# A change to a kernel

A Trainium2 kernel in Tile. Each change is traced through the code before it is run; then its result is given, and at the end why.

## The inputs

From the reference program:

~~~python
D_MODEL = 1024
BATCH = 1
SEQ = 256
DEPTH = 4
N_MIXERS = 3
HD = 64
H_MIX = 12
H_MEM = 4
MIX_W = H_MIX * HD
MEM_W = H_MEM * HD
N_MEM = 256
D_FF = 2816
ROPE_THETA = 10000.0
EPS = 1e-6
NEG = -1e30
FORCE = 1e9
RET_H = 6
RET_DK = 64
RET_DV = 128
RET_CHUNK = 128
DSA_H = 12
IDX_H = 8
IDX_D = 64
DSA_TOPK_MAX = 256
Q_BLK = 128
NSA_H = 12
NSA_G = 4
CMP_L = 32
CMP_S = 16
SLC_L = 64
SLC_N_MAX = 16
WIN = 512
SLC_Q_BLK = 16
N_A = (DEPTH + 2) // 3
N_B = (DEPTH + 1) // 3
N_C = DEPTH // 3
RET_SIZES = [RET_H * RET_DK, RET_H * RET_DK, RET_H * RET_DV, RET_H * RET_DV, MEM_W]
DSA_SIZES = [DSA_H * HD, HD, HD, IDX_H * IDX_D, IDX_D, IDX_H, MEM_W]
NSA_SIZES = [NSA_H * HD] + [NSA_G * HD] * 6 + [NSA_H * 3, MEM_W]
RET_COLS = sum(RET_SIZES)
DSA_COLS = sum(DSA_SIZES)
NSA_COLS = sum(NSA_SIZES)
kernel_name = 'hybrid_interleaved_retention_dsa_nsa_macaron'
_drawn_inputs = setup_inputs
def setup_inputs(seed: int = 0) -> dict:
    key = jax.random.key(seed)
    ks = jax.random.split(key, 24)
    f32 = jnp.float32
    def nrm(k, shape, fan_in):
        return jax.random.normal(k, shape, f32) * (fan_in ** -0.5)
    def gain(k, shape):
        return 1.0 + 0.05 * jax.random.normal(k, shape, f32)
    return {
        'x': jax.random.normal(ks[0], (BATCH, SEQ, D_MODEL), f32),
        'mem': jax.random.normal(ks[1], (BATCH, N_MEM, D_MODEL), f32),
        'ffn_norm': gain(ks[2], (DEPTH, 2, D_MODEL)),
        'ffn_w_gate': nrm(ks[3], (DEPTH, 2, D_MODEL, D_FF), D_MODEL),
        'ffn_w_up': nrm(ks[4], (DEPTH, 2, D_MODEL, D_FF), D_MODEL),
        'ffn_w_down': nrm(ks[5], (DEPTH, 2, D_FF, D_MODEL), D_FF),
        'mix_norm': gain(ks[6], (DEPTH, D_MODEL)),
        'w_out': nrm(ks[7], (DEPTH, MIX_W + MEM_W, D_MODEL), MIX_W + MEM_W),
        'mem_norm': gain(ks[8], (DEPTH, D_MODEL)),
        'mem_w_kv': nrm(ks[9], (DEPTH, D_MODEL, 2 * MEM_W), D_MODEL),
        'mem_qn': gain(ks[10], (DEPTH, HD)),
        'mem_kn': gain(ks[11], (DEPTH, HD)),
        'ret_w_in': nrm(ks[12], (N_A, D_MODEL, RET_COLS), D_MODEL),
        'dsa_w_in': nrm(ks[13], (N_B, D_MODEL, DSA_COLS), D_MODEL),
        'dsa_qn': gain(ks[14], (N_B, HD)),
        'dsa_kn': gain(ks[15], (N_B, HD)),
        'nsa_w_in': nrm(ks[16], (N_C, D_MODEL, NSA_COLS), D_MODEL),
        'nsa_qn': gain(ks[17], (N_C, HD)),
        'nsa_kn': gain(ks[18], (N_C, 3, HD)),
        'nsa_cmp_pos_k': 0.1 * jax.random.normal(ks[19], (N_C, CMP_L, HD), f32),
        'nsa_cmp_pos_v': 0.1 * jax.random.normal(ks[20], (N_C, CMP_L, HD), f32),
        'nsa_cmp_wk': nrm(ks[21], (N_C, CMP_L, HD, HD), CMP_L * HD),
        'nsa_cmp_wv': nrm(ks[22], (N_C, CMP_L, HD, HD), CMP_L * HD),
    }
def setup_inputs(seed=0):
    import zlib
    import numpy as np
    out = dict(_drawn_inputs(seed))
    spreads = {}
    factors = {'mem_norm': 4.438,
     'mem_qn': 5.937,
     'mem_kn': 6.04,
     'dsa_qn': 5.957,
     'dsa_kn': 6.41,
     'nsa_qn': 6.382,
     'nsa_kn': 6.835,
     'nsa_cmp_pos_k': 5.347}
    for name, (base, spread) in spreads.items():
        noise = np.random.default_rng([zlib.crc32(name.encode()), seed]).standard_normal(out[name].shape)
        drawn = base * np.exp(spread * noise) if base else spread * noise
        out[name] = __import__('jax').numpy.asarray(drawn.astype(out[name].dtype))
    for name, factor in factors.items():
        out[name] = (out[name] * factor).astype(out[name].dtype)
    return out
~~~

## The kernel

This version passes the check below. Parts that the changes do not touch are left out, as marked.

~~~python
from contextlib import ExitStack
import numpy as np
import concourse.bass as bass
import concourse.tile as tile
from concourse import mybir
F32 = mybir.dt.float32
F32R = mybir.dt.float32r
BF = mybir.dt.bfloat16
AF = mybir.ActivationFunctionType
OP = mybir.AluOpType
AX = mybir.AxisListType
PSUM = bass.MemoryType.PSUM
DEPTH = 4
NEG = -1.0e30
GONE = -3.0e38
EPS = 1e-6
FFN_ORDER = [("g", 0), ("g", 1), ("g", 2), ("g", 3), ("d", 0), ("g", 4), ("g", 5), ("d", 1),
             ("g", 6), ("g", 7), ("d", 2), ("g", 8), ("g", 9), ("d", 3), ("g", 10), ("d", 5), ("d", 4)]
C_CS, C_TRI, C_GI, C_DK, C_CM, C_ANY, C_CCS, C_BM = 0, 256, 384, 390, 396, 524, 525, 653
C_N = 657
B_ID, B_NEG, B_TRI, B_CMP = 0, 128, 256, 512
B_N = 542
def constants():
    f = np.zeros((128, C_N), np.float32)
    inv = np.float32(10000.0) ** (-np.arange(32, dtype=np.float32) / np.float32(32))
    def cs(pos):
        ang = (pos.astype(np.float32)[:, None] * inv[None, :]).astype(np.float64)
        c, s = np.cos(ang), np.sin(ang)
        return np.concatenate([c, c, -s, s], axis=1)
# ... lines 30 to 33 left out
    f[:60, C_BM:C_BM + 4] = np.tile(np.arange(4), 15)[:, None] == np.arange(4)
# ... lines 35 to 43 left out
    b[:, B_TRI + 128:B_TRI + 256] = p[None, :] > p[:, None]
    for t in range(2):
        b[:, B_CMP + 15 * t:B_CMP + 15 * t + 15] = (31 + 16 * np.arange(15))[None, :] > (p + 128 * t)[:, None]
    return f, b.astype(mybir.dt.np(BF))
HALVES = 9
WAIT = {"rq": 2, "rk": 3, "mq": 1, "dq": 1, "ik": 3, "dk": 4, "iq": 1, "nk": 3, "h": 2, "mkv": 4, "m0": 2, "m1": 1,
        "z": 1, "ck": 3, "cv": 4, "g": 1}
FLIP, BACK = (9, 9, 9), 8
RATE = [1, 1]
BOTH = 0
JRATE = 2
CMPAT, MEMAT = (0, 1), (1.5, 1.5)
KEYS = ((0, 2), (1, 3))
TURNS = [(1.7, [6, 7]), (2.8, [0, 1, 2]), (9, [3, 4, 5])]
WARM = 9
A1, A2, A4 = 12, 13, 9
BANKS = {"A": ("A", 4), "B": ("B", 2), "C": ("C", 2)}
CHUNK_DECAY = [float(np.exp(128 * np.log(1.0 - 2.0 ** (-5.0 - h)))) for h in range(6)]
class Net:
    def __init__(self, ctx, tc, a, layers):
        self.tc, self.nc, self.a = tc, tc.nc, a
        self.layers = layers
        def pool(name, **k):
            return ctx.enter_context(tc.tile_pool(name=name, bufs=1, **k))
        self.cp, self.wp, self.ap, self.sp = pool("const"), pool("weights"), pool("act"), pool("small")
        self.ps = pool("psum", space=PSUM)
        self.units, self.raw, self.parts = [], {}, {}
        self.n_fetch = self.n_split = 0
        self.seq, self.due, self.queue, self.rate, self.memkv = [], [], [[], []], [1, 1], {}
        self.ticks = 0
        self.joint, self.open = [], []
        self.st, self.splits = [{}, {}], []
        self.plan()
    def t4(self, shape, name, dt=F32):
        return self.ap.tile(shape, dt, name=name, tag="a4", bufs=A4)
    def t2(self, shape, name, dt=F32):
        return self.ap.tile(shape, dt, name=name, tag="a2", bufs=A2)
    def t1(self, shape, name, dt=F32):
        return self.ap.tile(shape, dt, name=name, tag="a1", bufs=A1)
    def ts(self, n, name):
        if n <= 16:
            return self.sp.tile([128, n], F32, name=name, tag="s16", bufs=40)
        return self.sp.tile([128, n], F32, name=name, tag="s60", bufs=5)
    def bank(self, name, kind):
        tag, bufs = BANKS[kind]
        return self.ps.tile([128, 512], F32, name=name, tag=tag, bufs=bufs)
    def pA(self, name):
        return [self.bank(f"{name}{b}", "A") for b in range(2)]
    def pB(self, name):
        return self.bank(name, "B")
    def pC(self, name):
        return self.bank(name, "C").rearrange("p (a b) -> p a b", a=4)
    def plan(self):
        a = self.a
        def ffn(i, j):
            for kind, u in FFN_ORDER:
                if kind == "g":
                    self.units.append(("w", [a["gu"][i, j, u, 0], a["gu"][i, j, u, 1]], None))
                elif u < 5:
                    self.units.append(("w", [a["dn"][i, j, 2 * u], a["dn"][i, j, 2 * u + 1]], None))
                else:
                    self.units.append(("w", [a["dn"][i, j, 10]], None))
        def memory(i):
            self.units.append(("w", [a["memT"]], None))
            self.units.append(("w", [a["mkv"][i, 0], a["mkv"][i, 1]], i))
            self.seq.append((len(self.units) - 2, 2))
        def both(n, first=0):
            self.seq += [(n, first), (n, 1 - first)]
# ... lines 112 to 138 left out
    def fetch(self):
# ... lines 140 to 144 left out
        for ap in self.units[u][1]:
            n = ap.shape[1]
            r = self.wp.tile([128, n], F32, name="raw", tag="raw", bufs=3)
# ... lines 148 to 153 left out
    def split(self):
# ... lines 155 to 160 left out
        def quarter(b, r, q):
            n = r.shape[1]
            hi = self.wp.tile([128, n // 2], F32R, name="hi", tag="hi", bufs=HALVES)
            lo = self.wp.tile([128, n // 2], F32R, name="lo", tag="lo", bufs=HALVES)
# ... lines 165 to 176 left out
        for b, r in enumerate(self.raw.pop(u)):
            for q in range(2):
                self.splits.append((u, lambda b=b, r=r, q=q: quarter(b, r, q)))
    def split_some(self, n, upto=-1):
        while self.splits and (n > 0 or self.splits[0][0] <= upto):
            self.splits.pop(0)[1]()
            n -= 1
    def advance(self):
        self.fetch()
        self.split()
    def mm3(self, out, ah, al, bh, bl, start, stop):
        mm = self.nc.tensor.matmul
        mm(out, ah, bh, start=start, stop=False)
        mm(out, ah, bl, start=False, stop=False)
        mm(out, al, bh, start=False, stop=stop)
    def project(self, out, s, u, order=range(8)):
        pr = self.parts[u]
        n = pr[0][0].shape[1] // 2
        order = list(order)
        for i, k in enumerate(order):
            wh, wl = pr[k // 2]
            c = slice(k % 2 * n, k % 2 * n + n)
            self.mm3(out[:, :n], s[0][:, k], s[1][:, k], wh[:, c], wl[:, c], i == 0, i == len(order) - 1)
            if i == 3:
                self.tick()
        return n
    def tick(self):
        due, self.due = self.due, []
        for n, fn in due:
            if n <= 1:
                fn()
            else:
                self.due.append((n - 1, fn))
        self.split_some(1 if len(self.splits) < 9 else 2)
        self.ticks += 1
        for t, q in enumerate(self.queue):
            n = self.rate[t]
            for _ in range(int(self.ticks * n) - int((self.ticks - 1) * n)):
                if q:
                    q.pop(0)()
        for _ in range(int(self.ticks * JRATE) - int((self.ticks - 1) * JRATE)):
            self.step()
    def push(self, key, t, first, second=None):
        i = len(self.joint)
        while i and self.joint[i - 1][0] > key:
            i -= 1
        self.joint.insert(i, (key, t, first, second))
    def step(self):
        if self.joint and len(self.open) < 2:
            key, t, first, second = self.joint[0]
            if second is None and any(o[0] == t for o in self.open):
                self.open.pop(0)[1]()
                return
            self.joint.pop(0)
            first()
            if second is not None:
                self.open.append((t, second))
        elif self.open:
            self.open.pop(0)[1]()
    def later(self, n, fn):
        todo = [fn]
        def once():
            while todo:
                todo.pop()()
        self.due.append((n, once))
        return once
    def flush(self, t):
        due, self.due = self.due, []
        for _, fn in due:
            fn()
        while any(o[0] == t for o in self.open) or any(j[1] == t for j in self.joint):
            self.step()
        while self.queue[t]:
            self.queue[t].pop(0)()
            if BOTH and self.queue[1 - t]:
                self.queue[1 - t].pop(0)()
        self.rate[t] = 1
    def rsqrt(self, ss, n, mul, add, name, rows=128):
        nc = self.nc
        m = self.ts(n, name + "_m")
        nc.gpsimd.tensor_scalar(m[:rows], ss, mul, add, op0=OP.mult, op1=OP.add)
        r = self.ts(n, name)
        nc.gpsimd.tensor_tensor(r[:rows], m[:rows], self.neghalf[:rows, :n], op=OP.pow)
        return r
    def norm_half(self, t, g, b, st):
        nc = self.nc
        if b == 0:
            st["s"] = (self.ap.tile([128, 8, 128], F32R, name=f"sh{t}", bufs=1),
                       self.ap.tile([128, 8, 128], F32R, name=f"sl{t}", bufs=1))
# ... lines 266 to 276 left out
    def norm_stats(self, t, st):
        nc = self.nc
        scr = self.t4([128, 1024], "scr")
        ss = self.ts(1, "ss")
        nc.scalar.activation(scr, self.X[t], AF.Square, accum_out=ss)
        r = self.rsqrt(ss, 1, 1.0 / 1024, EPS, "rstd")
        rh = self.ts(1, "rh")
        nc.gpsimd.tensor_scalar(rh, r, 0.5, None, op0=OP.mult)
        r2 = self.ts(1, "r2")
        nc.gpsimd.tensor_tensor(r2, r, r, op=OP.mult)
        st["n"] = (st["s"], r, rh, r2)
    def rope(self, dst, src, cs, heads, name, dup=0):
        nc = self.nc
        c, s = cs
# ... lines 291 to 299 left out
        return a, b
    def head_sq(self, src, heads, scale, name):
        nc = self.nc
        n = heads * 64
        sq = (self.t2 if n > 256 else self.t1)([128, heads, 64], name + "_sq")
        nc.scalar.activation(sq.rearrange("p h d -> p (h d)"), src, AF.Square, scale=scale)
        ss = self.ts(heads, name + "_ss")
        nc.vector.tensor_reduce(ss, sq, axis=AX.X, op=OP.add)
        return ss
    def turn(self, dst, srcs, eng, rows=128):
        nc = self.nc
        p = self.pC("pT")
        for k, s in enumerate(srcs):
            nc.tensor.transpose(p[:, k, :rows], s, self.ident[:rows, :rows])
        if eng == "act":
            nc.scalar.activation(dst, p[:, :len(srcs), :rows], AF.Copy)
        else:
            nc.vector.tensor_copy(dst, p[:, :len(srcs), :rows])
    def group(self, nk, heads, mask, scale, values, out, name):
        nc = self.nc
        nh = len(heads)
        m = nh // 2
        nch = nk // 128
        k = {}
        def weights():
            S = k["S"] = self.pA(name + "_s")
            Sv = [x[:, :m * nk].rearrange("p (m k) -> p m k", k=nk) for x in S]
            for b in range(2):
                if mask is not None:
                    n = mask.shape[1]
                    nc.tensor.matmul(Sv[b][:, :, nk - n:], self.cb[:, B_NEG:B_NEG + 128],
                                     mask[:, None, :].to_broadcast([128, m, n]), start=True, stop=True)
                for h in range(b, nh, 2):
                    nc.tensor.matmul(Sv[b][:, h // 2], heads[h][0](), heads[h][1], start=mask is None, stop=True,
                                     skip_group_check=mask is not None)
            mx = self.ts(nh, "mx")
            nb = self.ts(nh, "nb")
            swap = lambda x: x.rearrange("p (m b) -> p b m", b=2)
            P = k["P"] = self.t4([128, nh, nk], name + "_p")
            for b in range(2):
                nc.vector.tensor_reduce(swap(mx)[:, b], Sv[b], axis=AX.X, op=OP.max)
                nc.vector.scalar_tensor_tensor(swap(nb)[:, b], swap(mx)[:, b], -1.0, swap(scale)[:, b],
                                               op0=OP.mult, op1=OP.mult)
                for h in range(b, nh, 2):
                    nc.scalar.activation(P[:, h], Sv[b][:, h // 2], AF.Exp, bias=nb[:, h:h + 1],
                                         scale=scale[:, h:h + 1])
        def products():
            P = k["P"]
            items = [(h, c) for b in range(2) for h in range(b, nh, 2) for c in range(nch)]
            O = k["S"][0][:, :nh * 65].rearrange("p (h d) -> p h d", d=65)
            for g in range(0, len(items), 4):
                it = items[g:g + 4]
                PT = self.t2([128, 4, 128], name + "_pt")
                self.turn(PT[:, :len(it)], [P[:, h, c * 128:(c + 1) * 128] for h, c in it],
                          "act" if (g // 4) % 2 else "dve")
                for j, (h, c) in enumerate(it):
                    nc.tensor.matmul(O[:, h], PT[:, j], values(c, h), start=c == 0, stop=c == nch - 1)
            den = self.ts(nh, "den")
            nc.vector.reciprocal(den, O[:, :, 64])
            out(O, den)
        return weights, products
    def push_groups(self, t, groups):
        q = self.queue[t]
        for i, (w, p) in enumerate(groups):
            q.append(w)
            if i:
                q.append(groups[i - 1][1])
        q.append(groups[-1][1])
    def y_turn(self, t, ops, y, ks):
        nc = self.nc
        if not ops:
            ops["s"] = (self.ap.tile([128, 8, 128], F32R, name=f"sh{t}", bufs=1),
                        self.ap.tile([128, 8, 128], F32R, name=f"sl{t}", bufs=1))
        st = ops["s"]
        p = self.pC("pT")
        for i, k in enumerate(ks):
            nc.tensor.transpose(p[:, i], y[:, k * 128:(k + 1) * 128], self.ident)
        i = 0
        while i < len(ks):
            j = i + 1
            while j < len(ks) and ks[j] == ks[j - 1] + 1:
                j += 1
            d = slice(ks[i], ks[i] + j - i)
            nc.scalar.activation(st[0][:, d], p[:, i:j], AF.Copy)
            nc.vector.tensor_sub(st[1][:, d], p[:, i:j], st[0][:, d].bitcast(F32))
            i = j
    def mem_chain(self):
        for i in self.layers:
            um = yield
            self.mem_kv(i, um, um + 1)
    def mem_kv(self, i, um, uw):
        nc = self.nc
        mh, ml = zip(*self.parts[um])
        kT = self.t2([128, 2, 256], "mkT")
        V = self.t2([128, 2, 4, 65], "mV")
        self.memkv[i] = kT, V
        nc.gpsimd.memset(V[:, :, :, 64:65], 1.0)
        class Stationary:
            def __init__(self, tiles, c):
                self.t, self.c = [x.rearrange("p (k m) -> p k m", k=4) for x in tiles], c
            def __getitem__(self, key):
                return self.t[key[1] // 4][:, key[1] % 4, self.c]
        for m in range(2):
            p = self.pB("pmkv")
# ... lines 404 to 413 left out
            nc.vector.tensor_reduce(ss, sq, axis=AX.X, op=OP.add)
            rk = self.rsqrt(ss, 4, 1.0 / 64, EPS, "mrk")
            k1 = self.t1([128, 4, 64], "mk1")
            nc.gpsimd.tensor_tensor(k1, k0, rk[:, :, None].to_broadcast([128, 4, 64]), op=OP.mult)
            def turn(k1=k1, c=c):
                pt = self.pC("pT")
                for j in range(2):
                    nc.tensor.transpose(pt[:, j], k1[:, 2 * j:2 * j + 2].rearrange("p h d -> p (h d)"), self.ident)
                nc.scalar.activation(kT[:, :, c], pt[:, :2], AF.Copy, scale=self.mqk[:, i:i + 1])
            self.later(WAIT["mkv"], turn)
            self.tick()
    def mem_query(self, t, i, src, r, y):
        nc = self.nc
        q = self.t1([128, 256], "mq")
        nc.scalar.activation(q, src, AF.Copy, scale=r)
        ss = self.head_sq(src, 4, r, "mq")
        sc = self.rsqrt(ss, 4, 1.0, 64 * EPS, "msc")
        qT = self.t1([128, 2, 128], "mqT")
        ready = self.later(WAIT["mq"], lambda: self.turn(qT, [q[:, :128], q[:, 128:]], "dve"))
        kT, V = self.memkv[i]
        e = lambda h: slice(h % 2 * 64, h % 2 * 64 + 64)
        def query(h):
            ready()
            return qT[e(h), h // 2]
        heads = [(lambda h=h: query(h), kT[e(h), h // 2]) for h in range(4)]
        def out(O, den):
            nc.vector.tensor_mul(y[:, 768:].rearrange("p (h d) -> p h d", d=64), O[:, :, :64],
                                 den[:, :, None].to_broadcast([128, 4, 64]))
        return self.group(256, heads, None, sc, lambda c, h: V[:, c, h], out, "mem")
    def retention(self, t, ops, i, nrm):
        nc, L = self.nc, self.L
        s, r, rh, r2 = nrm
        y = self.t4([128, 1024], f"y{t}")
        cst = self.cf
        que = self.queue[t]
        f = self.ts(6, "rf")
        nc.gpsimd.tensor_scalar(f, cst[:, C_GI:C_GI + 6], r, None, op0=OP.mult)
        f2 = self.ts(6, "rf2")
        nc.gpsimd.tensor_tensor(f2, f, f, op=OP.mult)
        fh = self.ts(6, "rfh")
        nc.gpsimd.tensor_scalar(fh, f, rh, None, op0=OP.mult)
        dk = self.ts(6, "rdk")
        nc.gpsimd.tensor_scalar(dk, cst[:, C_DK:C_DK + 6], r2, None, op0=OP.mult)
        cs = self.cs(t)
        flat = lambda x: x.rearrange("p h d -> p (h d)")
        u = yield
        p = self.pB("p0")
# ... lines 461 to 463 left out
        nc.vector.tensor_add(q, a, b)
        k = self.t2([128, 6, 64], "rk")
        a, b = self.rope(None, p[:, 384:], cs, 2, "rrk")
        nc.gpsimd.tensor_tensor(k[:, :2], a, b, op=OP.add)
        qT = self.t2([128, 3, 128], "rqT")
        self.later(WAIT["rq"], lambda: self.turn(qT, [flat(q[:, 2 * j:2 * j + 2]) for j in range(3)], "act"))
        u = yield
        p = self.pB("p1")
        self.project(p, s, u)
        mem = self.mem_query(t, i, p[:, 256:], r, y)
        a, b = self.rope(None, p[:, :256], cs, 4, "rrk2")
        nc.gpsimd.tensor_tensor(k[:, 2:], a, b, op=OP.add)
        kd = self.t2([128, 6, 64], "rkd")
        nc.gpsimd.tensor_tensor(kd, k, dk[:, :, None].to_broadcast([128, 6, 64]), op=OP.mult)
        kT = self.t2([128, 3, 128], "rkT")
        self.later(WAIT["rk"], lambda: self.turn(kT, [flat(kd[:, 2 * j:2 * j + 2]) for j in range(3)], "act"))
        A = self.t4([128, 2, 3, 128], "rA")
        def inner():
            S = self.pA("rs")
            for b in range(2):
                for h in range(b, 6, 2):
                    e = slice(h % 2 * 64, h % 2 * 64 + 64)
                    nc.tensor.matmul(S[b][:, h // 2 * 128:h // 2 * 128 + 128], kT[e, h // 2], qT[e, h // 2],
                                     start=True, stop=True)
                nc.vector.tensor_mul(A[:, b], S[b][:, :384].rearrange("p (m k) -> p m k", k=128),
                                     cst[:, None, C_TRI:C_TRI + 128].to_broadcast([128, 3, 128]))
        que += [lambda: None] * WAIT["m0"] + [mem[0], inner, mem[1]]
        u = yield
        p = self.pB("p2")
        self.project(p, s, u)
        v = self.t4([128, 768], "rv")
        nc.scalar.activation(v[:, :512], p, AF.Copy)
        u = yield
        p = self.pB("p3")
        self.project(p, s, u)
        nc.scalar.activation(v[:, 512:], p[:, :256], AF.Copy)
        sg = self.t4([128, 768], "rsg")
        th = self.t2([128, 512], "rth")
        nc.scalar.activation(th[:, :256], p[:, 256:], AF.Tanh, scale=rh)
        nc.vector.scalar_tensor_tensor(sg[:, :256], th[:, :256], 1.0, p[:, 256:], op0=OP.add, op1=OP.mult)
        on = self.t4([128, 6, 128], "ron")
        onf = flat(on)
        def outer():
            O = self.pA("ro")
            Ov = lambda h: O[h % 2][:, h // 2 * 128:h // 2 * 128 + 128]
            for h in range(6):
                if t:
                    e = slice(h % 2 * 64, h % 2 * 64 + 64)
                    nc.tensor.matmul(Ov(h), qT[e, h // 2], L["state"][e, h // 2], start=True, stop=False)
                nc.tensor.matmul(Ov(h), A[:, h % 2, h // 2], v[:, h * 128:(h + 1) * 128], start=not t, stop=True)
            if not t:
                state = L["state"] = self.t2([128, 3, 128], "state")
                for j in range(3):
                    pz = self.pC("pT").rearrange("p a b -> p (a b)")
                    nc.tensor.matmul(pz[:, :256], flat(kd[:, 2 * j:2 * j + 2]), v[:, j * 256:j * 256 + 256],
                                     start=True, stop=True)
                    for e in range(2):
# ... lines 521 to 532 left out
            rs = self.rsqrt(va, 6, 1.0, EPS, "rrs")
            sc = self.ts(6, "rsc")
            nc.gpsimd.tensor_tensor(sc, rs, fh, op=OP.mult)
            bi = self.ts(6, "rbi")
            nc.vector.scalar_tensor_tensor(bi, mvv[:, :, 0], -1.0, sc, op0=OP.mult, op1=OP.mult)
            for h in range(6):
                nc.scalar.activation(on[:, h], Ov(h), AF.Identity, bias=bi[:, h:h + 1], scale=sc[:, h:h + 1])
        que.append(outer)
        que.append(lambda: nc.vector.tensor_mul(y[:, :256], onf[:, :256], sg[:, :256]))
        u = yield
        p = self.pB("p4")
        self.project(p, s, u)
        nc.scalar.activation(th, p, AF.Tanh, scale=rh)
        nc.vector.scalar_tensor_tensor(sg[:, 256:], th, 1.0, p, op0=OP.add, op1=OP.mult)
        def last():
            nc.vector.tensor_mul(y[:, 256:768], onf[:, 256:], sg[:, 256:])
            self.y_turn(t, ops, y, [2, 3, 4, 5])
        que += [lambda: self.y_turn(t, ops, y, [6, 7, 0, 1]), last]
    def queries(self, t, p, r, cs, sc, z, qT):
        nc = self.nc
        ss = self.head_sq(p[:, :384], 6, r, "dq")
        rq = self.rsqrt(ss, 6, 1.0, 64 * EPS, "dq")
        nc.gpsimd.tensor_scalar(sc[:, 6 * z:6 * z + 6], rq, r, None, op0=OP.mult)
        q = self.t2([128, 6, 64], "dq")
        a, b = self.rope(None, p[:, :384], cs, 6, "dq")
        nc.vector.tensor_add(q, a, b)
        qt = self.t2([128, 3, 128], "dqT")
        flat = lambda x: x.rearrange("p h d -> p (h d)")
        qT.append((qt, self.later(WAIT["dq"], lambda: self.turn(qt, [flat(q[:, 2 * j:2 * j + 2]) for j in range(3)],
                                                                "act"))))
    def query(self, qT, h):
        qt, ready = qT[h // 6]
        ready()
        return qt[h % 2 * 64:h % 2 * 64 + 64, h % 6 // 2]
    def dsa(self, t, ops, i, nrm):
        nc, L = self.nc, self.L
        s, r, rh, r2 = nrm
        que = self.queue[t]
        nk = 128 * (t + 1)
        y = self.t4([128, 1024], f"y{t}")
        flat = lambda x: x.rearrange("p h d -> p (h d)")
        if t == 0:
            L["ikT"] = self.t1([128, 256], "ikT")
            L["kT"] = self.t1([128, 256], "kT")
            L["v"] = self.t1([128, 2, 65], "dv")
            nc.gpsimd.memset(L["v"][:, :, 64:65], 1.0)
        u = yield
        p = self.pB("p0")
        self.project(p, s, u)
        ab = lambda x: x.to_broadcast([128, 2, 64])
        a, b = self.rope(None, p[:, 0:64], self.cs(t), 1, "ik")
        ik0 = self.t1([128, 1, 64], "ik0")
# ... lines 585 to 587 left out
        ss = self.head_sq(p[:, 64:128], 1, r, "dk")
        rk = self.rsqrt(ss, 1, 1.0 / 64, EPS, "drk")
        rr = self.ts(1, "drr")
        nc.gpsimd.tensor_tensor(rr, rk, r, op=OP.mult)
        a, b = self.rope(None, p[:, 64:128], L["kcs"][t], 1, "dk")
        k0 = self.t1([128, 1, 64], "k0")
# ... lines 594 to 597 left out
        iw = self.ts(8, "iw")
        nc.vector.tensor_copy(iw, p[:, 192:200])
        mem = self.mem_query(t, i, p[:, 200:456], r, y)
        c = slice(t * 128, t * 128 + 128)
        self.later(WAIT["ik"], lambda: self.turn(L["ikT"][:, None, c], [flat(ik)], "dve"))
        self.later(WAIT["dk"], lambda: self.turn(L["kT"][:, None, c], [flat(k)], "dve"))
        que += [lambda: None] * WAIT["m0"] + [mem[0]] + [lambda: None] * WAIT["m1"] + [mem[1]]
        u = yield
        p = self.pB("p1")
        self.project(p, s, u)
        iq = self.t2([128, 8, 64], "iq")
        a, b = self.rope(None, p, self.cs(t), 8, "iq")
        nc.vector.tensor_add(iq, a, b)
        iqT = self.t2([128, 4, 128], "iqT")
        self.later(WAIT["iq"], lambda: self.turn(iqT, [flat(iq[:, 2 * j:2 * j + 2]) for j in range(4)], "act"))
        acc = self.t1([128, 256], "score")
        if t:
            nc.gpsimd.memset(acc[:, :128], 0.0)
        nc.gpsimd.tensor_copy(acc[:, nk - 128:nk], self.cf[:, C_CM:C_CM + 128])
        unsel = self.t1([128, 256], "unsel", BF)
        def score(h0):
            S = self.pA("is")
            Sv = [x[:, :2 * nk].rearrange("p (m k) -> p m k", k=nk) for x in S]
            rel = self.t4([128, 2, 2, nk], "rel")
            for b in range(2):
                for h in range(h0 + b, h0 + 4, 2):
                    e = slice(h % 2 * 64, h % 2 * 64 + 64)
                    nc.tensor.matmul(Sv[b][:, (h - h0) // 2], iqT[e, h // 2], L["ikT"][e, :nk],
                                     start=True, stop=True)
                nc.scalar.activation(rel[:, b], Sv[b], AF.Relu)
            for h in range(h0, h0 + 4):
                nc.vector.scalar_tensor_tensor(acc[:, :nk], rel[:, h % 2, (h - h0) // 2], iw[:, h:h + 1],
                                               acc[:, :nk], op0=OP.mult, op1=OP.add)
        def select():
            for _ in range(8):
                m8 = self.ts(8, "m8")
                nc.vector.max(m8, acc[:, :nk])
                nc.vector.match_replace(acc[:, :nk], in_to_replace=m8, in_values=acc[:, :nk], imm_value=GONE)
            nc.vector.scalar_tensor_tensor(unsel[:, :nk], acc[:, :nk], GONE,
                                           self.cb[:, B_TRI + 256 - nk:B_TRI + 256],
                                           op0=OP.not_equal, op1=OP.max)
        que += [lambda: score(0), lambda: score(4), select]
        mask = unsel[:, :nk]
        sc = self.ts(12, "dsc")
        qT = []
        for z in range(2):
            u = yield
            p = self.pB("p2")
            self.project(p, s, u)
            self.queries(t, p, r, L["qcs"][t], sc, z, qT)
        steps = [[0, 1, 2, 3], [4, 5, 6, 7], [8, 9, 10, 11]] if t else [list(range(6)), list(range(6, 12))]
        groups = []
        e = lambda h: slice(h % 2 * 64, h % 2 * 64 + 64)
        for hs in steps:
            heads = [(lambda h=h: self.query(qT, h), L["kT"][e(h), :nk]) for h in hs]
            def out(O, den, hs=hs):
                nc.vector.tensor_mul(
                    y[:, hs[0] * 64:hs[-1] * 64 + 64].rearrange("p (h d) -> p h d", d=64), O[:, :, :64],
                    den[:, :, None].to_broadcast([128, len(hs), 64]))
                self.y_turn(t, ops, y, list(range(hs[0] // 2, hs[-1] // 2 + 1)))
            groups.append(self.group(nk, heads, mask, sc[:, hs[0]:hs[-1] + 1], lambda c, h: L["v"][:, c], out, "dsa"))
        que.append(lambda: self.y_turn(t, ops, y, [6, 7]))
        self.push_groups(t, groups)
    def nsa(self, t, ops, i, nrm):
        nc, L = self.nc, self.L
        s, r, rh, r2 = nrm
        que = self.queue[t]
        nk = 128 * (t + 1)
        nb = 15 if t else 7
        nr = 4 * nb
        y = self.t4([128, 1024], f"y{t}")
        flat = lambda x: x.rearrange("p h d -> p (h d)")
        cst = self.cf
        u = yield
        if t == 0:
            L["z"] = [self.t4([128, 16, 15, 4], f"z{c}") for c in "kv"]
            L["cw"] = self.wp.tile([128, 2048], F32, name="raw", tag="raw", bufs=3)
# ... lines 675 to 679 left out
        for c in range(2):
            nc.scalar.activation(kc[:, c], p[:, 256 * c:256 * c + 256].rearrange("p (g o d) -> p g o d", g=4, o=1)
                                 .to_broadcast([128, 4, 2, 64]), AF.Copy, scale=r)
        if t == 0:
            L["ckT"] = self.ts(60, "ckT")
            L["bd"] = self.t1([128, 4, 64], "bd")
        ckT, bd = L["ckT"], L["bd"]
        W = {}
        def blocks(c):
# ... lines 689 to 691 left out
            for l2 in range(2):
                e = slice(64 * l2, 64 * l2 + 64)
                for half in range(2):
                    m0 = 1 if (half and not t) else 0
                    m1 = 7 if (t and not half) else 8
                    n0 = m0 + 8 * t - half
                    n = m1 - m0
                    src = pt[e].rearrange("p g (m l o) -> p l m g o", l=8, o=2)[:, :, m0:m1, :, l2]
                    pos = self.cpos[c][e, 8 * half:8 * half + 8]
# ... lines 701 to 703 left out
        def conv(c, kv):
            pc = self.pC("pT").rearrange("p a b -> p (a b)")
            for lp in range(16):
                nc.tensor.matmul(pc[:60, :64], L["z"][c][:, lp].rearrange("p n g -> p (n g)"), cw[:, c, lp],
                                 start=lp == 0, stop=lp == 15)
            nc.scalar.activation(kv, pc[:60, :64], AF.Copy)
# ... lines 710 to 724 left out
        def compress_v():
            vv = self.t1([128, 64], "cv")[:60]
            conv(1, vv)
            nc.vector.tensor_mul(bd[:60], vv[:, None, :].to_broadcast([60, 4, 64]),
                                 cst[:60, C_BM:C_BM + 4, None].to_broadcast([60, 4, 64]))
            self.turn(ckT[:, None, :60], [W["kk"]], "dve", rows=60)
# ... lines 731 to 744 left out
        rk = self.rsqrt(ss, 8, 1.0 / 64, EPS, "nrk")
        rr = self.ts(8, "nrr")
        nc.gpsimd.tensor_scalar(rr, rk, r, None, op0=OP.mult)
# ... lines 748 to 761 left out
        sc = self.ts(12, "nsc")
        qT = []
        Q = lambda h: self.query(qT, h)
        mask = self.cb[:, B_TRI + 128:B_TRI + 256]
        state = {"seen": set()}
        def add(O, w, h0, n):
            i = h0
            while i < h0 + n:
# ... lines 770 to 782 left out
                i = j
        def attention(*parts):
            heads, cols = [], []
            for b_, h0, n in parts:
                for h in range(h0, h0 + n):
                    heads.append((lambda h=h: Q(h), L["kT"][h % 2 * 64:h % 2 * 64 + 64, 2 * b_ + h % 4 // 2, :nk]))
                    cols.append((b_, h % 4))
            if len(parts) == 1:
                scl = sc[:, parts[0][1]:parts[0][1] + parts[0][2]]
            else:
                scl = self.ts(len(heads), "nsc2")
                n = 0
                for b_, h0, m in parts:
                    nc.gpsimd.tensor_copy(scl[:, n:n + m], sc[:, h0:h0 + m])
                    n += m
            def out(O, den):
                w = self.ts(len(heads), "gw")
                n = 0
                for b_, h0, m in parts:
                    g0 = 12 * (1 + b_) + h0
                    nc.vector.tensor_mul(w[:, n:n + m], den[:, n:n + m], gt[:, g0:g0 + m])
                    add(O[:, n:n + m, :64], w[:, n:n + m], h0, m)
                    n += m
            return self.group(nk, heads, mask, scl, lambda c, h: L["v"][cols[h][0]][:, c, cols[h][1]], out, "nsa")
        def cmp_products():
            P, S, den = W["P"], W["S"], W["den"]
            PT = self.t2([128, 3, 128], "cpt")
# ... lines 810 to 816 left out
            for h0, n in ((0, 6), (6, 2), (8, 4)):
                O = S[h0 // 8][:, h0 % 8 * 64:(h0 % 8 + n) * 64].rearrange("p (h d) -> p h d", d=64)
                add(O, den[:, h0:h0 + n], h0, n)
        def cmp_weights():
            S = W["S"] = self.pA("cs")
# ... lines 822 to 834 left out
            D = self.t1([128, 3, nb, 4], "cd")
            for b in range(2):
                for g in range(2):
                    nc.vector.tensor_sub(D[:, :, :, 2 * g + b],
                                         Sv[b].rearrange("p (r g) n -> p g r n", g=2)[:, g],
                                         mx.rearrange("p (r g) -> p g r", g=4)[:, 2 * g + b, :, None]
                                         .to_broadcast([128, 3, nb]))
            nc.gpsimd.tensor_tensor(D, D, sc.rearrange("p (r o g) -> p r o g", r=3, o=1)
                                    .to_broadcast([128, 3, nb, 4]), op=OP.mult)
            P = W["P"] = self.t1([128, 3, nb, 4], "cp")
            nc.scalar.activation(P.rearrange("p r n g -> p (r n g)"), D.rearrange("p r n g -> p (r n g)"), AF.Exp)
            den = W["den"] = self.ts(12, "cden")
            nc.vector.tensor_reduce(den.rearrange("p (r g) -> p r g", g=4), P.rearrange("p r n g -> p r g n"),
                                    axis=AX.X, op=OP.add)
            nc.vector.reciprocal(den, den)
            nc.vector.tensor_mul(den, den, gt[:, :12])
        for z in range(2):
            u = yield
            p = self.pB("p1")
            self.project(p, s, u)
            if not z:
                gt = self.ts(36, "gt")
                nc.scalar.activation(gt, p[:, 384:420], AF.Tanh, scale=rh)
                nc.gpsimd.tensor_scalar(gt, gt, 0.5, 0.5, op0=OP.mult, op1=OP.add)
                if not t:
                    nc.gpsimd.tensor_scalar(gt[:, :12], gt[:, :12], cst[:, C_ANY:C_ANY + 1], None, op0=OP.mult)
            self.queries(t, p, r, L["qcs"][t], sc, z, qT)
            h = 6 * z
            if t:
                gs = [attention((0, h, 4)), attention((1, h, 4)), attention((0, h + 4, 2), (1, h + 4, 2))]
            else:
                gs = [attention((0, h, 6)), attention((1, h, 6))]
            if z:
                gs.insert(CMPAT[t], (cmp_weights, cmp_products))
            def push(z=z, gs=gs):
                for x, g in enumerate(gs):
                    self.push((KEYS[t][z], x), t, *g)
            self.later(WAIT["g"], push)
        self.rate[t] = RATE[t]
        u = yield
        p = self.pB("p0")
        self.project(p, s, u)
        mem = self.mem_query(t, i, p[:, :256], r, y)
        self.push((KEYS[t][1], MEMAT[t]), t, *mem)
        for x, ks in TURNS:
            self.push((KEYS[t][1], x), t, lambda ks=ks: self.y_turn(t, ops, y, ks))
    def cs(self, t):
        c = self.cf[:, C_CS + 128 * t:C_CS + 128 * (t + 1)]
        return c[:, :64], c[:, 64:]
    def layer_consts(self, i):
        nc = self.nc
        kind = i % 3
        self.L = {}
        if kind == 0:
            return
        n = 2 if kind == 1 else 4
        ga = self.t4([128, n, 2, 64], "ga")
        nc.gpsimd.dma_start(ga.rearrange("p a b d -> p (a b d)"), self.a["dgain" if kind == 1 else "ngain"])
        m = 3 if kind == 2 else 2
        tab = self.ap.tile([128, 3, 2, 2, 64], F32, name="tab", bufs=1)
        def table(dst, g, base, rows):
            b = base.rearrange("p (c d) -> p c d", c=2)
            nc.gpsimd.tensor_tensor(dst, b, ga[:rows, g], op=OP.mult)
# ... lines 898 to 902 left out
        if kind == 1:
            self.L["kcs"] = pick(1)
        else:
            self.L["kcs"] = [pick(1), pick(2)]
            ct = self.L["ccs"] = self.t1([128, 2, 64], "ct")
            table(ct[:60], 3, self.cf[:60, C_CCS:C_CCS + 128], 60)
            self.cpos = []
            for c in range(2):
                q = self.ts(16, f"cpos{c}")
                nc.gpsimd.dma_start(q, self.a["cpos"][c])
                self.cpos.append(q)
    def ffn(self, t, g, st):
        nc = self.nc
        H, acc, nd = {}, None, 0
        X = self.X[t]
        for kind, ui in FFN_ORDER:
# ... lines 919 to 921 left out
            if kind == "g":
# ... lines 923 to 929 left out
                hl = H[ui] = self.t2([128, 2, 2, 128], "hT", F32R)
                def turn(h=h, hl=hl):
                    c = self.pC("pT")
                    for k in range(2):
                        nc.tensor.transpose(c[:, k], h[:, k * 128:k * 128 + 128], self.ident)
                    nc.scalar.activation(hl[:, 0], c[:, :2], AF.Copy)
                    nc.vector.tensor_sub(hl[:, 1], c[:, :2], hl[:, 0].bitcast(F32))
# ... lines 937 to 961 left out
    def chain(self, t):
        nc = self.nc
        X = self.X[t]
# ... lines 965 to 989 left out
    def run(self):
        nc, a = self.nc, self.a
        cp = self.cp
        self.X = [cp.tile([128, 1024], F32, name=f"x{t}") for t in range(2)]
        self.cf = cp.tile([128, C_N], F32, name="cf")
        self.cb = cp.tile([128, B_N], BF, name="cb")
        self.ident = cp.tile([128, 128], F32, name="ident")
        self.gains = cp.tile([128, 16, 8], F32, name="gains")
        self.neghalf = cp.tile([128, 12], F32, name="neghalf")
# ... lines 999 to 1001 left out
        warm = cp.tile([128, 512], BF, name="warm")
# ... lines 1003 to 1005 left out
        for _ in range(WARM):
# ... lines 1007 to 1021 left out
        mq = cp.tile([128, 2, 4], F32, name="mqk")
        nc.gpsimd.dma_start(mq.rearrange("p a b -> p (a b)"), a["mqk"])
        late = []
        def memory():
            self.mqk = cp.tile([128, 4], F32, name="mqkp")
            nc.gpsimd.tensor_tensor(self.mqk, mq[:, 0], mq[:, 1], op=OP.mult)
            self.rmem = []
            for m in range(2):
# ... lines 1030 to 1035 left out
                r = cp.tile([128, 1], F32, name=f"rmem{m}")
# ... lines 1037 to 1052 left out
def units_of(w, cols):
    lead = w.shape[:-2]
    n = w.shape[-1] // cols
    z = w.reshape(lead + (2, 4, 128, n, cols))
    m = len(lead)
    z = z.transpose(tuple(range(m)) + (m + 3, m, m + 2, m + 1, m + 4))
    return z.reshape(lead + (n, 2, 128, 4 * cols))
# ... lines 1060 to 1063 left out
    mem = g("mem").reshape(256, 1024)
# ... lines 1065 to 1086 left out
    q, kc, vc, ks, vs, kw, vw, ga, qm = np.split(w, np.cumsum([768] + [256] * 6 + [36])[:8], axis=1)
# ... lines 1088 to 1102 left out
    def gain_rows(rows):
        r = np.concatenate([np.concatenate([x, x[32:], x[:32]]) for x in rows])
        return np.broadcast_to(r[None], (128, r.shape[0]))
    out["dgain"] = gain_rows([g("dsa_qn")[0], g("dsa_kn")[0]])
    nk = g("nsa_kn")[0]
# ... lines 1108 to 1115 left out
def build(nc, arrays, layers=range(DEPTH)):
    a = {n: nc.dram_tensor(n, v.shape, mybir.dt.from_np(v.dtype), kind="ExternalInput").ap()
         for n, v in arrays.items()}
    a["out"] = nc.dram_tensor("out", (256, 1024), F32, kind="ExternalOutput").ap()
    with tile.TileContext(nc) as tc:
        with ExitStack() as ctx:
            Net(ctx, tc, a, list(layers)).run()
def kernel(**inputs):
    import concourse.bacc as bacc
    from concourse.bass_utils import run_bass_kernel_spmd
    arrays = layout(inputs)
    nc = bacc.Bacc("TRN2", target_bir_lowering=False, num_devices=1)
    build(nc, arrays)
    r = run_bass_kernel_spmd(nc, [arrays], core_ids=[0])
    return r.results[0]["out"].reshape(1, 256, 1024)
~~~

## The check

Each version is built for the chip and then run in the instruction-level simulator with its race detector on. The run must end, and the outputs must be finite and agree with the reference within bounds. A version can fail by a data race, a semaphore race, a deadlock, NaN or inf, wrong values, a read of memory that it has not written, or a refusal by the build. The simulator fills memory that was never written with NaN and refuses most reads of bytes that still belong to an earlier tile. Tile gives a tile its slot at its first write; tiles of one tag take their slots in the order in which the code first writes them, while other ready work may be reordered; a deadlock over slots is found when the kernel is built.

## Change 1, to the kernel above

~~~diff
--- before.py
+++ after.py
@@ -47,10 +47,10 @@
     return f, b.astype(mybir.dt.np(BF))
 HALVES = 9
 WAIT = {"rq": 2, "rk": 3, "mq": 1, "dq": 1, "ik": 3, "dk": 4, "iq": 1, "nk": 3, "h": 2, "mkv": 4, "m0": 2, "m1": 1,
-        "z": 1, "ck": 3, "cv": 4, "g": 1}
+        "z": 1, "ck": 3, "cv": 4, "g": 1, "dg": 1}
 FLIP, BACK = (9, 9, 9), 8
-RATE = [1, 1]
-BOTH = 0
+R_MEM, R_IN, R_OUT, R_Y = (0, 2), (1, 3), (4, 5), (6, 7)
+D_MEM, D_SC, D_G = (0, 1), (2, 3), ((4, 5), (6, 7))
 JRATE = 2
 CMPAT, MEMAT = (0, 1), (1.5, 1.5)
 KEYS = ((0, 2), (1, 3))
@@ -69,7 +69,7 @@
         self.ps = pool("psum", space=PSUM)
         self.units, self.raw, self.parts = [], {}, {}
         self.n_fetch = self.n_split = 0
-        self.seq, self.due, self.queue, self.rate, self.memkv = [], [], [[], []], [1, 1], {}
+        self.seq, self.due, self.memkv = [], [], {}
         self.ticks = 0
         self.joint, self.open = [], []
         self.st, self.splits = [{}, {}], []
@@ -209,11 +209,6 @@
                 self.due.append((n - 1, fn))
         self.split_some(1 if len(self.splits) < 9 else 2)
         self.ticks += 1
-        for t, q in enumerate(self.queue):
-            n = self.rate[t]
-            for _ in range(int(self.ticks * n) - int((self.ticks - 1) * n)):
-                if q:
-                    q.pop(0)()
         for _ in range(int(self.ticks * JRATE) - int((self.ticks - 1) * JRATE)):
             self.step()
     def push(self, key, t, first, second=None):
@@ -224,15 +219,15 @@
     def step(self):
         if self.joint and len(self.open) < 2:
             key, t, first, second = self.joint[0]
-            if second is None and any(o[0] == t for o in self.open):
-                self.open.pop(0)[1]()
+            if isinstance(second, tuple) and any(o[0] == t and o[1] <= second for o in self.open):
+                self.open.pop(0)[2]()
                 return
             self.joint.pop(0)
             first()
-            if second is not None:
-                self.open.append((t, second))
+            if callable(second):
+                self.open.append((t, key, second))
         elif self.open:
-            self.open.pop(0)[1]()
+            self.open.pop(0)[2]()
     def later(self, n, fn):
         todo = [fn]
         def once():
@@ -246,11 +241,6 @@
             fn()
         while any(o[0] == t for o in self.open) or any(j[1] == t for j in self.joint):
             self.step()
-        while self.queue[t]:
-            self.queue[t].pop(0)()
-            if BOTH and self.queue[1 - t]:
-                self.queue[1 - t].pop(0)()
-        self.rate[t] = 1
     def rsqrt(self, ss, n, mul, add, name, rows=128):
         nc = self.nc
         m = self.ts(n, name + "_m")
@@ -358,13 +348,6 @@
             nc.vector.reciprocal(den, O[:, :, 64])
             out(O, den)
         return weights, products
-    def push_groups(self, t, groups):
-        q = self.queue[t]
-        for i, (w, p) in enumerate(groups):
-            q.append(w)
-            if i:
-                q.append(groups[i - 1][1])
-        q.append(groups[-1][1])
     def y_turn(self, t, ops, y, ks):
         nc = self.nc
         if not ops:
@@ -445,7 +428,6 @@
         s, r, rh, r2 = nrm
         y = self.t4([128, 1024], f"y{t}")
         cst = self.cf
-        que = self.queue[t]
         f = self.ts(6, "rf")
         nc.gpsimd.tensor_scalar(f, cst[:, C_GI:C_GI + 6], r, None, op0=OP.mult)
         f2 = self.ts(6, "rf2")
@@ -476,9 +458,10 @@
         kd = self.t2([128, 6, 64], "rkd")
         nc.gpsimd.tensor_tensor(kd, k, dk[:, :, None].to_broadcast([128, 6, 64]), op=OP.mult)
         kT = self.t2([128, 3, 128], "rkT")
-        self.later(WAIT["rk"], lambda: self.turn(kT, [flat(kd[:, 2 * j:2 * j + 2]) for j in range(3)], "act"))
+        ready = self.later(WAIT["rk"], lambda: self.turn(kT, [flat(kd[:, 2 * j:2 * j + 2]) for j in range(3)], "act"))
         A = self.t4([128, 2, 3, 128], "rA")
         def inner():
+            ready()
             S = self.pA("rs")
             for b in range(2):
                 for h in range(b, 6, 2):
@@ -487,7 +470,7 @@
                                      start=True, stop=True)
                 nc.vector.tensor_mul(A[:, b], S[b][:, :384].rearrange("p (m k) -> p m k", k=128),
                                      cst[:, None, C_TRI:C_TRI + 128].to_broadcast([128, 3, 128]))
-        que += [lambda: None] * WAIT["m0"] + [mem[0], inner, mem[1]]
+        self.later(WAIT["m0"], lambda: [self.push((R_MEM[t], 0), t, *mem), self.push((R_IN[t], 0), t, inner)])
         u = yield
         p = self.pB("p2")
         self.project(p, s, u)
@@ -537,8 +520,10 @@
             nc.vector.scalar_tensor_tensor(bi, mvv[:, :, 0], -1.0, sc, op0=OP.mult, op1=OP.mult)
             for h in range(6):
                 nc.scalar.activation(on[:, h], Ov(h), AF.Identity, bias=bi[:, h:h + 1], scale=sc[:, h:h + 1])
-        que.append(outer)
-        que.append(lambda: nc.vector.tensor_mul(y[:, :256], onf[:, :256], sg[:, :256]))
+        def mul():
+            nc.vector.tensor_mul(y[:, :256], onf[:, :256], sg[:, :256])
+        self.push((R_OUT[t], 0), t, outer)
+        self.push((R_OUT[t], 1), t, mul)
         u = yield
         p = self.pB("p4")
         self.project(p, s, u)
@@ -547,7 +532,8 @@
         def last():
             nc.vector.tensor_mul(y[:, 256:768], onf[:, 256:], sg[:, 256:])
             self.y_turn(t, ops, y, [2, 3, 4, 5])
-        que += [lambda: self.y_turn(t, ops, y, [6, 7, 0, 1]), last]
+        self.push((R_Y[t], 0), t, lambda: self.y_turn(t, ops, y, [6, 7, 0, 1]), (R_Y[t], 0))
+        self.push((R_Y[t], 1), t, last)
     def queries(self, t, p, r, cs, sc, z, qT):
         nc = self.nc
         ss = self.head_sq(p[:, :384], 6, r, "dq")
@@ -567,7 +553,6 @@
     def dsa(self, t, ops, i, nrm):
         nc, L = self.nc, self.L
         s, r, rh, r2 = nrm
-        que = self.queue[t]
         nk = 128 * (t + 1)
         y = self.t4([128, 1024], f"y{t}")
         flat = lambda x: x.rearrange("p h d -> p (h d)")
@@ -601,7 +586,7 @@
         c = slice(t * 128, t * 128 + 128)
         self.later(WAIT["ik"], lambda: self.turn(L["ikT"][:, None, c], [flat(ik)], "dve"))
         self.later(WAIT["dk"], lambda: self.turn(L["kT"][:, None, c], [flat(k)], "dve"))
-        que += [lambda: None] * WAIT["m0"] + [mem[0]] + [lambda: None] * WAIT["m1"] + [mem[1]]
+        self.later(WAIT["m0"], lambda: self.push((D_MEM[t], 0), t, *mem))
         u = yield
         p = self.pB("p1")
         self.project(p, s, u)
@@ -636,32 +621,39 @@
             nc.vector.scalar_tensor_tensor(unsel[:, :nk], acc[:, :nk], GONE,
                                            self.cb[:, B_TRI + 256 - nk:B_TRI + 256],
                                            op0=OP.not_equal, op1=OP.max)
-        que += [lambda: score(0), lambda: score(4), select]
+        for f in (lambda: score(0), lambda: score(4), select):
+            self.push((D_SC[t], 0), t, f)
         mask = unsel[:, :nk]
         sc = self.ts(12, "dsc")
         qT = []
+        e = lambda h: slice(h % 2 * 64, h % 2 * 64 + 64)
+        def attention(hs):
+            heads = [(lambda h=h: self.query(qT, h), L["kT"][e(h), :nk]) for h in hs]
+            def out(O, den):
+                nc.vector.tensor_mul(
+                    y[:, hs[0] * 64:hs[-1] * 64 + 64].rearrange("p (h d) -> p h d", d=64), O[:, :, :64],
+                    den[:, :, None].to_broadcast([128, len(hs), 64]))
+            return self.group(nk, heads, mask, sc[:, hs[0]:hs[-1] + 1], lambda c, h: L["v"][:, c], out, "dsa")
+        steps = [[[0, 1, 2, 3]], [[4, 5, 6, 7], [8, 9, 10, 11]]] if t else [[list(range(6))], [list(range(6, 12))]]
         for z in range(2):
             u = yield
             p = self.pB("p2")
             self.project(p, s, u)
             self.queries(t, p, r, L["qcs"][t], sc, z, qT)
-        steps = [[0, 1, 2, 3], [4, 5, 6, 7], [8, 9, 10, 11]] if t else [list(range(6)), list(range(6, 12))]
-        groups = []
-        e = lambda h: slice(h % 2 * 64, h % 2 * 64 + 64)
-        for hs in steps:
-            heads = [(lambda h=h: self.query(qT, h), L["kT"][e(h), :nk]) for h in hs]
-            def out(O, den, hs=hs):
-                nc.vector.tensor_mul(
-                    y[:, hs[0] * 64:hs[-1] * 64 + 64].rearrange("p (h d) -> p h d", d=64), O[:, :, :64],
-                    den[:, :, None].to_broadcast([128, len(hs), 64]))
-                self.y_turn(t, ops, y, list(range(hs[0] // 2, hs[-1] // 2 + 1)))
-            groups.append(self.group(nk, heads, mask, sc[:, hs[0]:hs[-1] + 1], lambda c, h: L["v"][:, c], out, "dsa"))
-        que.append(lambda: self.y_turn(t, ops, y, [6, 7]))
-        self.push_groups(t, groups)
+            def push(z=z):
+                g = D_G[t]
+                for hs in steps[z]:
+                    self.push((g[z], hs[-1]), t, *attention(hs))
+                if t:
+                    turns = [(7, (g[0], 9), [6, 7, 0, 1]), (11, (g[1], 7), [2, 3]), (12, (g[1], 11), [4, 5])]
+                else:
+                    turns = [(11, (g[0], 9), [6, 7, 0, 1]), (12, (g[1], 11), [2, 3, 4, 5])]
+                for x, k, ks in turns if z else []:
+                    self.push((g[1], x), t, lambda ks=ks: self.y_turn(t, ops, y, ks), k)
+            self.later(WAIT["dg"], push)
     def nsa(self, t, ops, i, nrm):
         nc, L = self.nc, self.L
         s, r, rh, r2 = nrm
-        que = self.queue[t]
         nk = 128 * (t + 1)
         nb = 15 if t else 7
         nr = 4 * nb
@@ -870,14 +862,14 @@
                 for x, g in enumerate(gs):
                     self.push((KEYS[t][z], x), t, *g)
             self.later(WAIT["g"], push)
-        self.rate[t] = RATE[t]
         u = yield
         p = self.pB("p0")
         self.project(p, s, u)
         mem = self.mem_query(t, i, p[:, :256], r, y)
         self.push((KEYS[t][1], MEMAT[t]), t, *mem)
         for x, ks in TURNS:
-            self.push((KEYS[t][1], x), t, lambda ks=ks: self.y_turn(t, ops, y, ks))
+            k = (KEYS[t][1], x)
+            self.push(k, t, lambda ks=ks: self.y_turn(t, ops, y, ks), k)
     def cs(self, t):
         c = self.cf[:, C_CS + 128 * t:C_CS + 128 * (t + 1)]
         return c[:, :64], c[:, 64:]
~~~

### Trace

1. Hunks in order.
 - Constants: `RATE`, `BOTH` go; `"dg": 1` and the key tables `R_*`, `D_*` arrive.
 - `__init__`, `tick`, `flush`: the per-row-tile queues and rates go; only `joint` and `open` remain.
 - `step`: `open` holds `(t, key, second)`; a tuple `second` is now a barrier key.
 - `push_groups` goes.
 - `retention`: mem, `inner`, `outer`, `mul`, `y_turn`, `last` move to `push`; `inner` calls `ready()`. Tags a4, a2, banks A and C.
 - `dsa`: mem, scores, `select`, groups and turns move to `push`; groups are split by `z`.
 - `nsa`: `que` and the rate line go; turns carry their own key.

2. Does `step` always advance? A barrier entry returns only after `self.open.pop(0)[2]()`, so `open` shrinks. A plain entry is popped and run. With two open, the `elif self.open` branch closes one. Tuple entries are not callable and are never appended. `flush` therefore ends. Indices match: `o[1]` is the key, `[2]` the function.

3. Bank tag A has 4 buffers and each `pA` takes two. A first half starts only with `len(self.open) < 2`, so one group may be open while another, a score, `inner` or `outer` takes the other pair. Two open groups fill four, and the next step must close one. Within the joint list the demand never passes four. The output projection in `chain` is left out; old `push_groups` likewise emitted w0, w1 before p0, so two groups of row tile 1 open there is not a new kind of state.

4. Retention ticks, with alternating units as `both` gives (the calls in `plan` are left out) and a second tick in `run` after each: t0 p0 = T1, t1 p0 = T3, t0 p1 = T5, t1 p1 = T7, up to t1 p4 = T19. `WAIT["m0"]` is 2, set after T5: T6 lowers it, T7 pushes mem0 and `inner`. T7 steps: mem0 weights, then `inner`. Question: is `kT` written? `rk` is 3 and would fire at T8, so it is late by one tick, but `ready()` inside `inner` runs the turn first, from `kd` already written. `qT` has `rq` 2 after T1 and fires at T3. Closed by `ready()`.

5. Is the memory `kT` written before mem0 weights, now a tick earlier? Its turn is `self.later(WAIT["mkv"], turn)`, 4, and the `self.tick()` just after lowers it to 3. `self.memkv[i]` is looked up after p1's projection, so `mem_kv` is over before T5 at the latest; T5, T6, T7 fire it. `tick` runs due functions before its steps, and the turn stands earlier in the list. In dsa the lookup follows p0: T1, T2, T3, and mem0 is pushed at T3. Both close exactly.

6. Can `outer` of row tile 1 run before `L["state"]` exists? Outer0 is pushed after T13 with key (4,0), outer1 after T15 with (5,0). T14 steps: outer0, mul0. T16: outer1, mul1. Even if both were waiting, 4 sorts before 5. `inner` keys 1 and 3 were pushed by T9, before either. `v` is complete after p3, where `outer` is pushed. Ordered.

7. The turn with barrier (6,0) or (7,0) closes any open entry of its row tile with a smaller key, mem included, so `y[:, 768:]` is written. `mul` has key (4,1) or (5,1), so columns 0 to 255 are written. `last` writes 256 to 767 itself before turning 2 to 5; its `sg[:, 256:]` is written before the push. `sh`/`sl` have one buffer each, and the turns are pushed after the last projection with the old operands. No cycle there.

8. Retention a4 slots, limit 9. T7: mem P0, A0; T8: y0 with P0 freed: 2. T9: P1, A1, then v0: five; T10: y1 with P1 freed, then v1: six. After T13 sg0: A0, A1, v0, v1, y0, y1, sg0 = 7. T14: on0 makes 8, then A0 and v0 go. After T15 sg1; T16 on1: A1, v1, y0, y1, sg0, sg1, on0, on1 = 8. Part of `outer` is left out.

9. DSA scores. `ik` is 3: t0 fires at T4, t1 at T6. `iq` is 1: t0 at T6, t1 at T8. Score0 is pushed after T5, first stepped at T6, after due functions. Score1 is pushed after T7 and steps no earlier than T8. So both halves of `ikT` exist. This has two spare ticks with the alternating order; an extra tick elsewhere only helps. The three equal keys keep order, since `push` moves past strictly larger keys only.

10. DSA steps: T3 mem0 both halves; T5 mem1 both halves; T6 score0(0), score0(4); T7 select0; T8 score1(0), score1(4); T9 select1; T10 group t0 z0, both halves. `unsel` precedes its groups because keys 2, 3 are below 4. `dk` 4 fires at T5 and T7, before T10. `dq` is queued before `dg`, and `query` calls `ready()` anyway.

11. Heads and turns. t1 z0 pushes heads 0 to 3; z1 pushes 4 to 11, when both `qT` entries and all of `sc` exist. t0: group (5,11) is pushed first, the turn with the equal key lands after it; barrier (4,9) covers mem (0,0) and heads 0 to 5 for chunks 6, 7, 0, 1. Turn (5,12) with (5,11) covers chunks 2 to 5. t1: order is group (7,7), turn (7,7), group (7,11), turns (7,11), (7,12); barriers (6,9), (7,7), (7,11) give heads 0–3, 4–7, 8–11. Each chunk is written once, before its turn. `attention(hs)` binds its own `hs`, so late binding does not strike.

12. Does the new order overfill a2 (13)? `mkT`, `mV` end sooner than before (T5, not T8), and `iqT` for t0 ends at T6 and for t1 at T8, where the old queue reached scores at T7 to T10. Four `dqT` no longer overlap two `iqT`. a1: both `acc` tiles also end sooner. No growth appears; rope temporaries are left out.

13. NSA: turn keys (K,1.7), (K,2.8), (K,9) with barriers equal to themselves. Mem at 1.5 precedes [6,7]; cmp at x 0 or 1 and z 0 groups precede 2.8; everything precedes 9. z 1 groups are pushed before the turns. The relaxed test excludes none that matters. Whether unseen lines still name `que` or `self.queue` cannot be told; no verdict rests on it.

14. Engines are unchanged everywhere; semaphores come from recorded accesses. The riskiest access is score1's read of `L["ikT"]` at T5, closed by due functions running before `self.step()` in `tick`; next is `inner`'s `kT`, closed by `ready()`. No fault was found; the forecast is that the check is met, with remaining risk in slot counts of left-out lines.

Verdict before the run: it passes the check (chance of passing: 83 in 100).

### Result

The version passed the check.

## Why change 1 passed

A near version read memory that it had not written, or went out of bounds:

~~~text
RuntimeError: Attempt to read data for sbuf tensor rkT_1997 (id: 375) accessed memory that's potentially conflicting with
  - rrq_a_1865 (line 80, 
~~~

From that version to this one:

~~~diff
--- before.py
+++ after.py
@@ -459,7 +459,8 @@
         nc.gpsimd.tensor_tensor(kd, k, dk[:, :, None].to_broadcast([128, 6, 64]), op=OP.mult)
         kT = self.t2([128, 3, 128], "rkT")
-        self.later(WAIT["rk"], lambda: self.turn(kT, [flat(kd[:, 2 * j:2 * j + 2]) for j in range(3)], "act"))
+        ready = self.later(WAIT["rk"], lambda: self.turn(kT, [flat(kd[:, 2 * j:2 * j + 2]) for j in range(3)], "act"))
         A = self.t4([128, 2, 3, 128], "rA")
         def inner():
+            ready()
             S = self.pA("rs")
             for b in range(2):
@@ -641,14 +642,14 @@
             self.queries(t, p, r, L["qcs"][t], sc, z, qT)
             def push(z=z):
+                g = D_G[t]
                 for hs in steps[z]:
-                    self.push((D_G[t][z], hs[-1]), t, *attention(hs))
+                    self.push((g[z], hs[-1]), t, *attention(hs))
+                if t:
+                    turns = [(7, (g[0], 9), [6, 7, 0, 1]), (11, (g[1], 7), [2, 3]), (12, (g[1], 11), [4, 5])]
+                else:
+                    turns = [(11, (g[0], 9), [6, 7, 0, 1]), (12, (g[1], 11), [2, 3, 4, 5])]
+                for x, k, ks in turns if z else []:
+                    self.push((g[1], x), t, lambda ks=ks: self.y_turn(t, ops, y, ks), k)
             self.later(WAIT["dg"], push)
-        g = D_G[t]
-        if t:
-            turns = [(7, (g[0], 9), [6, 7, 0, 1]), (11, (g[1], 7), [2, 3]), (12, (g[1], 11), [4, 5])]
-        else:
-            turns = [(11, (g[0], 9), [6, 7, 0, 1]), (12, (g[1], 11), [2, 3, 4, 5])]
-        for x, k, ks in turns:
-            self.push((g[1], x), t, lambda ks=ks: self.y_turn(t, ops, y, ks), k)
     def nsa(self, t, ops, i, nrm):
         nc, L = self.nc, self.L
~~~

The easiest place to break was `inner`, which multiplies by `kT`. Old `que` ran two empty entries, then `mem[0]`, then `inner`, one per tick. With the row tiles alternating (`plan` is partly left out), tile 0's `inner` came at tick 9, after the `kT` turn due at tick 8.

The change pushes `mem` and `inner` after `WAIT["m0"]` = 2 ticks, and `JRATE` = 2 steps both at tick 7. `WAIT["rk"]` = 3 still puts the turn at tick 8, so `inner` is issued one tick before `kT` is written. Only `ready()` at the head of `inner` closes this: it runs the turn at once, and `once` empties `todo`, so the later due call does nothing.

The near version has the push without `ready()`; its other differing hunk moves the turns of `dsa`, which never touch `rkT`. Its message is a read of `rkT_1997` on bytes conflicting with `rrq_a_1865`, by its name a rope tile. The deciding rule comes from the check and the message: a tile gets its slot at its first write, and most reads of bytes still owned by an earlier tile are refused. That both tiles share tag `a2` is shown by the message, whose line 80 is in `t2`, though the body of `rope` is left out. The simulator pass settles nothing about the chip.

The trace in hindsight. The forecast was right. Step 4 decided it: `inner` at T7, turn due at T8, "`ready()` inside `inner` runs the turn first".

Step 12 is false once. "Four `dqT` no longer overlap two `iqT`": the first turn fired at T10, after tile 0's `iqT` was last read at T8, so none overlapped two.

Step 14 is false in one point: "score1's read of `L["ikT"]` at T5". By step 10, T5 runs mem1, and tile 1's first score runs at T8, two ticks after its `ik` turn.

Steps 4 to 6, 8 to 10 and 12 rest on an alternating order: `both` is printed, but its calls in `plan` are left out. Step 3 rests on `chain`. The pass settles the doubts over slot counts and leftover `que` names for this build.

To carry over. When deferred work moves from a one-per-tick queue to a faster scheduler, recount for each reader the tick at which it is issued against the tick of the delayed write it needs, and look for a call such as `ready()` that forces the write first.
